# A change to a kernel

A Trainium2 kernel in raw Bass. Each change is traced through the code before it is run; then its result is given, and at the end why.

## The inputs

From the reference program:

~~~python
D_MODEL = 1024
BATCH = 1
SEQ = 256
DEPTH = 2
CTX_LEN = 256
GRID_W = 64
N_MIXERS = 4
ALPHA = (2 * DEPTH) ** 0.25
BETA = (8 * DEPTH) ** -0.25
LN_EPS = 1e-5
ATT_HEADS = 8
ATT_HEAD_DIM = D_MODEL // (2 * ATT_HEADS)
ROPE_THETA = 10000.0
Q_BLOCK = 128
POOL_WINDOWS = (2, 4, 8, 16)
POOL_GROUP = D_MODEL // len(POOL_WINDOWS)
FFT_GROUPS = 4
FFT_GROUP = D_MODEL // FFT_GROUPS
HY_BANDS = 16
HY_EMB = 2 * HY_BANDS + 1
HY_FILTER_HIDDEN = 64
HY_TARGET = 1e-2
HY_FAST = 0.3
HY_SLOW = 1.5
N_EXPERTS = 16
N_GROUPS = 4
EXPERTS_PER_GROUP = N_EXPERTS // N_GROUPS
TOP_K = 2
D_EXPERT = 1024
MOE_BLOCK = 256
kernel_name = "hybrid_diffusion_interleaved_moe_trunk"
_drawn_inputs = setup_inputs
def setup_inputs(seed: int = 0) -> dict:
    key = jax.random.key(seed)
    ks = list(jax.random.split(key, 40))
    f32 = jnp.float32
    def nrm(i, shape, s):
        return jax.random.normal(ks[i], shape, f32) * s
    nA, nB, nC, nD = n_layers_of(0), n_layers_of(1), n_layers_of(2), n_layers_of(3)
    D = D_MODEL
    return {
        "x": nrm(0, (BATCH, SEQ, D), 1.0),
        "c": nrm(1, (BATCH, D), 1.0),
        "ctx": nrm(2, (BATCH, CTX_LEN, D), 1.0),
        "c_ctx": nrm(3, (D,), 1.0),
        "mod_w": nrm(4, (DEPTH, D, 6 * D), 0.3 * D ** -0.5),
        "mod_b": nrm(5, (DEPTH, 6 * D), 0.02),
        "ln_g": 1.0 + nrm(6, (DEPTH, 2, D), 0.02),
        "ln_b": nrm(7, (DEPTH, 2, D), 0.02),
        "attn_wqkv": nrm(8, (nA, D, 3 * D), D ** -0.5),
        "attn_wo": nrm(9, (nA, D, D), BETA * D ** -0.5),
        "attn_lam": nrm(10, (nA, 4, ATT_HEAD_DIM), 0.1),
        "attn_subln": 1.0 + nrm(11, (nA, 2 * ATT_HEAD_DIM), 0.02),
        "pool_w": nrm(12, (nB, len(POOL_WINDOWS), POOL_GROUP, POOL_GROUP), BETA * POOL_GROUP ** -0.5),
        "pool_scale": 1.0 + nrm(13, (nB, D), 0.02),
        "fnet_w": nrm(14, (nC, D, D), BETA * D ** -0.5),
        "fnet_b": nrm(15, (nC, D), 0.02),
        "hy_win": nrm(16, (nD, D, 3 * D), D ** -0.5),
        "hy_bin": nrm(17, (nD, 3 * D), 0.02),
        "hy_conv_w": nrm(18, (nD, 3, 3 * D), 3 ** -0.5),
        "hy_conv_b": nrm(19, (nD, 3 * D), 0.02),
        "hy_f1": nrm(20, (nD, HY_EMB, HY_FILTER_HIDDEN), HY_EMB ** -0.5),
        "hy_fb1": nrm(21, (nD, HY_FILTER_HIDDEN), 0.02),
        "hy_f2": nrm(22, (nD, HY_FILTER_HIDDEN, HY_FILTER_HIDDEN), HY_FILTER_HIDDEN ** -0.5),
        "hy_fb2": nrm(23, (nD, HY_FILTER_HIDDEN), 0.02),
        "hy_f3": nrm(24, (nD, HY_FILTER_HIDDEN, 2 * D), 0.02),
        "hy_freq": 1.0 + nrm(25, (nD, HY_FILTER_HIDDEN), 0.02),
        "hy_skip": nrm(26, (nD, D), 0.1),
        "hy_wo": nrm(27, (nD, D, D), BETA * D ** -0.5),
        "hy_bo": nrm(28, (nD, D), 0.02),
        "router_w": nrm(29, (D, N_EXPERTS), D ** -0.5),
        "router_b": nrm(30, (N_EXPERTS,), 0.01),
        "moe_wg": nrm(31, (DEPTH, N_EXPERTS, D, D_EXPERT), D ** -0.5),
        "moe_wu": nrm(32, (DEPTH, N_EXPERTS, D, D_EXPERT), D ** -0.5),
        "moe_wd": nrm(33, (DEPTH, N_EXPERTS, D_EXPERT, D), BETA * D_EXPERT ** -0.5),
    }
def setup_inputs(seed=0):
    import zlib
    import numpy as np
    out = dict(_drawn_inputs(seed))
    spreads = {}
    factors = {}
    for name, (base, spread) in spreads.items():
        noise = np.random.default_rng([zlib.crc32(name.encode()), seed]).standard_normal(out[name].shape)
        drawn = base * np.exp(spread * noise) if base else spread * noise
        out[name] = __import__('jax').numpy.asarray(drawn.astype(out[name].dtype))
    for name, factor in factors.items():
        out[name] = (out[name] * factor).astype(out[name].dtype)
    return out
~~~

## The kernel

This version passes the check below. Parts that the changes do not touch are left out, as marked.

~~~python
import math
from contextlib import ExitStack
import concourse.bass as bass
from concourse import mybir
F32 = mybir.dt.float32
I32 = mybir.dt.int32
ALU = mybir.AluOpType
ACT = mybir.ActivationFunctionType
AX = mybir.AxisListType.X
P = 128
D = 1024
KT = D // P
TOK = 256
TT = TOK // P
NB = 512
HALF = D // 2
HEADS, HD = 8, 64
HPJ = 4
KEYS = 2 * TOK
KEYT = KEYS // P
NE, NG, EG = 16, 4, 4
SLOTS = 64
DEPTH = 2
ALPHA = (2 * DEPTH) ** 0.25
EPS = 1e-5
LAM_INIT = 0.8 - 0.6 * math.exp(-0.3 * 0)
SCALE = HD ** -0.5
NMOD = 6 * D // NB
SH1, SC1, G1, SH2, SC2, G2 = range(6)
# ... lines 30 to 34 left out
PHASE_A = ([("mod", m) for m in (0, 2, 1, 3)]
# ... lines 36 to 38 left out
EARLY = {("mod", 0): (2, 1), ("mod", 2): (3, 1), ("k", 0): (0, 1), ("mod", 1): (1, 1), ("mod", 3): (6, 1),
         ("q", 0): (1, 2), ("v", 0): (0, 2), ("k", 1): (1, 3), ("q", 1): (0, 3), ("v", 1): (1, 4), ("wo", 0): (0, 4),
         ("wo", 1): (1, 5)}
FREED_BY = {("q", 0): ("mod", 1), ("v", 0): ("k", 0), ("k", 1): ("q", 0), ("q", 1): ("v", 0), ("v", 1): ("k", 1),
            ("wo", 0): ("q", 1), ("wo", 1): ("v", 1)}
SUMS = [(0, m) for m in range(4, NMOD)] + [(1, m) for m in range(NMOD)]
SUMS0 = NMOD - 4
# ... lines 46 to 51 stand in the diff
GROUPS = [(kind, j, t) for j in range(2) for kind, n in (("k", 4), ("q", 2), ("v", 4)) for t in range(n)]
EVAC, _n = [], {"dve": 0, "act": 0}
# ... lines 54 to 59 left out
STEPS = [(j, t, h) for j in range(2) for t in range(TT) for h in range(HPJ)]
NS = len(STEPS)
# ... lines 62 to 71 stand in the diff
C_PICK = C_ROW + 63
C_PLUS = C_PICK + NMOD + 16
C_LT = C_PLUS + 1
C_SUM = C_LT + EG * EG
C_EPS = C_SUM + NE
C_FLAT = C_EPS + 1
C_END = C_FLAT + 1
# ... lines 79 to 98 left out
    half = HD // 2
# ... lines 100 to 117 left out
def trunk(nc, x, c, ctx, c_ctx, mod_w, mod_b, ln_g, ln_b, attn_wqkv, attn_wo, attn_lam, attn_subln,
          pool_w, pool_scale, router_w, router_b, moe_wg, moe_wu, moe_wd, consts, rope, band, out):
    with ExitStack() as st:
# ... lines 121 to 123 left out
        def sem(name):
            if name not in sems:
                sems[name] = st.enter_context(nc.semaphore(name))
            return sems[name]
# ... lines 128 to 132 left out
        cst = sb("cst", C_END)
        rows = [sb(f"rows{i}", NB) for i in range(DEPTH)]
        modp = sb("modp", 2 * NB)
# ... lines 136 to 138 left out
        cols = sb("cols", 472 + 32 + 2)
        stat = sb("stat", 24)
        mv = sb("mv", 6 * TT)
        small = sb("small", 6 * 2 * NE)
# ... lines 143 to 148 left out
        rw = rwa[1]
        both = cols[:, 0:224].rearrange("p (s q m) -> p s q m", s=2, q=4)
        mcol = [both[:, :, :, 0:NMOD], cols[:, 224:320].rearrange("p (s q m) -> p s q m", s=2, q=4)]
        ncol = both[:, :, :, NMOD:]
        hcol = cols[:, 472:504].rearrange("p (w h q c) -> p w h q c", w=2, h=2, q=4)
        pcol = cols[:, 504:506]
        acol = [cols[:, 320 + 16 * n:336 + 16 * n].rearrange("p (s q h) -> p s q h", s=2, q=4) for n in range(3)]
        bcol = [cols[:, 368 + 16 * n:384 + 16 * n].rearrange("p (s q h) -> p s q h", s=2, q=4) for n in range(3)]
        xcol = cols[:, 416:464].rearrange("p (b n q h) -> p b n q h", b=2, n=3, q=4)
        flat = cols[:, 464:472]
        def one(a, k, s=0):
            return a[:, s, k % 4, k // 4:k // 4 + 1]
        def xone(b, n, k):
            return xcol[:, b, n, k % 4, k // 4:k // 4 + 1]
        def slot(s):
            return ring[:, s * UNIT:(s + 1) * UNIT]
# ... lines 165 to 171 left out
        sums = ([modp[:, i * NB:(i + 1) * NB] for i in range(2)] + [extra[:, i * NB:(i + 1) * NB] for i in range(2)]
                + [ring[:, e8 + 2 * D + i * NB:e8 + 2 * D + (i + 1) * NB] for i in range(4)])
# ... lines 174 to 176 left out
        small9 = ring[:, e9 + 2 * D:e9 + 3 * D]
        ybuf = ring[:, e9 + 3 * D:e9 + 4 * D]
        zbuf = [ring[:, e9:e9 + D], small9]
        pr = [work[:, b * 2 * NB:(b + 1) * 2 * NB].rearrange("p (n k) -> p n k", n=2) for b in range(2)]
        att = [tra[:, b * NB:(b + 1) * NB] for b in range(2)]
        aT = [tra[:, (2 + b) * NB:(3 + b) * NB] for b in range(2)]
        oT = [a.rearrange("p (k t) -> p k t", k=KT) for a in (ring[:, e8:e8 + D], tra[:, 0:D])]
# ... lines 184 to 186 left out
        cs = small9[:, 768:1024]
        mx = small[:, 0:4].rearrange("p (b n) -> p b n", b=2)
        nb = small[:, 4:8].rearrange("p (b n) -> p b n", b=2)
        sm = small[:, 8:12].rearrange("p (b n) -> p b n", b=2)
        rs = small[:, 12:16].rearrange("p (b n) -> p b n", b=2)
# ... lines 192 to 199 stand in the diff
        xT8 = work[:, :].rearrange("p (k t) -> p k t", k=KT)
        xg = [tra[:, b * D:(b + 1) * D].rearrange("p (k s) -> p k s", k=KT) for b in range(2)]
# ... lines 202 to 225 left out
            eng.wait_ge(sem("unit_used"), NA + v + 1)
        def early_used(eng, unit):
            eng.wait_ge(sem("unit_used"), A_POS[unit] + 1)
# ... lines 229 to 254 left out
        def further(eng, layer, chunk, body, first=None, end=None):
            eng.wait_ge(sem("routed"), layer + 1)
            chunks = eng.value_load(nchunk[0:1, 0:1], min_val=0, max_val=TOK // SLOTS - 1)
            with eng.If(chunks > 0):
# ... lines 259 to 264 left out
                        body(ci * NE + e, e)
                if end is not None:
# ... lines 267 to 272 stand in the diff
        @block.sync
        def _(sp):
            def load(dst, src, s):
                sp.dma_start(dst, src).then_inc(s, 16)
            load(crow[0:KT], c.rearrange("a (k p) -> (a k) p", p=P), sem("c_loaded"))
            load(crow[KT:2 * KT], c_ctx.rearrange("(k p) -> k p", p=P), sem("c_loaded"))
            load(cst[:, :], consts, sem("consts_loaded"))
            def load_early(unit):
                kind, i = unit
                if unit in FREED_BY:
                    early_used(sp, FREED_BY[unit])
                w, n = {"mod": (mod_w[0], i), "q": (attn_wqkv[0], i), "k": (attn_wqkv[0], 2 + i),
                        "v": (attn_wqkv[0], 4 + i), "wo": (attn_wo[0], i)}[kind]
# ... lines 286 to 298 stand in the diff
                    sp.wait_ge(sem("scores_done"), NS)
                elif v == 4:
                    sp.wait_ge(sem("pv_done"), NS)
                elif v == 5:
                    sp.wait_ge(sem("oT_done"), 2 * TT)
                elif v == 6:
                    sp.wait_ge(sem("mix_done"), 2)
                elif v == 7:
                    normed(sp, 0, 1)
                elif v < RING:
                    sp.wait_ge(sem("unit_used"), NA - RING + v + 1)
# ... lines 310 to 319 left out
            def further_loads(layer):
                def body(n, e):
                    used(sp, first_unit(layer, NE) - 1)
                    sp.wait_ge(sem(f"x{layer}_down"), n + 1)
                    for u in range(EU):
                        w = (moe_wg, moe_wu, moe_wd)[u // 2][layer]
                        src = w[bass.ds(e, 1), (u % 2) * HALF:(u % 2 + 1) * HALF, :].rearrange("e (p k) n -> p (e k) n", p=P)
                        load(slot(u).rearrange("p (k n) -> p k n", k=4), src, sem(f"x{layer}_loaded"))
                further(sp, layer, None, body, end=lambda: sp.wait_ge(sem("further_done"), layer + 1))
            for layer in range(DEPTH):
# ... lines 330 to 332 left out
                if layer == 0:
# ... lines 334 to 337 left out
                    load(slot(s)[:, 2048:2048 + TT * 4 * BAND], band, sem(f"ring_loaded_{s}"))
            for t in range(TT):
                for h in range(2):
                    sp.wait_ge(sem("out_ready"), 2 * t + h + 1)
                    load(out[0, t * P:(t + 1) * P, h * NB:(h + 1) * NB], xn[:, t * D + h * NB:t * D + (h + 1) * NB],
                         sem("stored"))
# ... lines 344 to 359 stand in the diff
                gate = joint[:, g * TOK:(g + 1) * TOK].unsqueeze(1).to_broadcast([P, 2, TOK])
                nc.gpsimd.tensor_tensor(pw[:, g], pw[:, g], gate, ALU.mult).then_inc(sem("pool_gated"), 1)
        @block.tensor
        def _(pe):
            mm = nc.tensor.matmul
            def bank(b, p0=0, p1=P, n0=0, n1=NB):
                return ps[p0:p1, b, n0:n1]
# ... lines 367 to 380 left out
            def turn_tokens(i):
                src = xn[:, i * D:(i + 1) * D] if i < TT else cin[:, i - TT, :]
                for b in range(2):
                    part = 2 * i + b
                    if part == 3:
                        pe.wait_ge(sem("cs_ready"), 2)
                    if part >= 4:
                        pe.wait_ge(sem("hT_copied"), part - 3)
                    turn_blocks(4 + part % 4, src[:, b * NB:(b + 1) * NB]).then_inc(sem("hT_done"), 1)
            def mod_parts(i):
# ... lines 391 to 396 left out
                last.then_inc(sem("unit_used"), 1)
            def mod_columns(i):
                m, bk = PHASE_A[i][1], (2, 3, 6, 7)[i]
                pe.wait_ge(sem("modp_copied"), i + 1)
                for q in range(4):
                    mm(bank(bk, 0, P, 2 * q, 2 * q + 2), sums[i % 2][:, q * P:q * P + P], cst[:, C_TWO:C_TWO + 2],
                       start=True, stop=False, skip_group_check=True)
                    last = mm(bank(bk, 0, P, 2 * q, 2 * q + 2), rows[0][:, q * P:q * P + P], pick(row_at(m), 2),
# ... lines 405 to 411 stand in the diff
                    n = BATCH * b + g
                    j = SUMS[n][1] // 4
                    last = mm(bank(7, 32 * g, 32 * g + 32), cst[:, C_ROW + 31 - j:C_ROW + 63 - j], sums[n % SUM_BUFS],
                              start=n < 4 or SUMS0 <= n < SUMS0 + 4, stop=True, skip_group_check=True)
                last.then_inc(sem("row_done"), 1)
# ... lines 417 to 431 left out
                ins.then_inc(sem("unit_used" if t == (1 if kind == "q" else 3) else "qkv_done"), 1)
# ... lines 433 to 479 left out
                    pe.wait_ge(sem("exp_done"), 2 * (s if s < 10 else s - 1))
# ... lines 481 to 485 left out
            def turn_probs(s):
                pe.wait_ge(sem("att_ready"), s + 1)
                if s:
                    pe.wait_ge(sem("aT_copied"), s)
                turn_blocks(4, att[s % 2]).then_inc(sem("aT_done"), 1)
            def values(s):
                j, t, h = STEPS[s]
                hh = HPJ * j + h
                pe.wait_ge(sem("aT_copied"), s + 1)
                out_of_psum(9 if j == 0 else 19)
                if s:
                    pe.wait_ge(sem("o_copied"), s)
                for k in range(KEYT):
                    last = mm(bank(5, 0, P, 0, P), aT[s % 2][:, k * P:k * P + P], vv[:, k, hh * P:hh * P + P],
                              start=(k == 0), stop=(k == KEYT - 1))
                last.then_inc(sem("pv_done"), 1)
            prev = 9
# ... lines 503 to 509 stand in the diff
                wo = early(("wo", h))
                pe.wait_ge(sem("oT_copied"), 2 * (t + 1))
# ... lines 512 to 524 stand in the diff
                before = [n for n in range(i) if JOB_BANK[n] == bk]
                if before:
                    pe.wait_ge(sem("job_out"), before[-1] + 1)
                what = JOBS[i]
# ... lines 529 to 541 stand in the diff
                    for h in range(2):
# ... lines 543 to 559 stand in the diff
                    prev = i
                if 10 + s in BATCH_AT:
# ... lines 562 to 574 stand in the diff
            pe.wait_ge(sem("aT_copied"), NS)
            pe.wait_ge(sem("o_copied"), NS)
# ... lines 577 to 583 stand in the diff
                    mm(bank(bk), ident, cst[:, 0:NB], start=True, stop=True, skip_group_check=True)
            def open_sums(t, k, start):
                to = bank(2 * t + k // 4)
                to = to.rearrange("p (f k) -> p k f", k=4) if start else to.rearrange("p (k f) -> p k f", k=4)
                return mm(to[:, k % 4, :], xT8[:, k, t * P:t * P + P], ident, start=start and k % 4 == 0, stop=True,
                          skip_group_check=True)
            def route(layer):
# ... lines 591 to 596 left out
                        keep_clock(NT_BANK[2], 3)
                keep_clock(0, 1)
                pe.wait_ge(sem("nT_act"), 2 * (layer + 1))
                pe.wait_ge(sem("nT_dve"), 2 * (layer + 1))
                pe.wait_ge(sem("rw_ready"), 2)
                for r in range(2):
                    for g in range(4):
                        k = 4 * r + g
                        last = mm(bank(4, 32 * g, 32 * g + 32, 0, TOK), rwa[layer][:, 32 * k:32 * k + 32],
                                  nT[:, k, :], start=(r == 0), stop=(r == 1), skip_group_check=True)
# ... lines 607 to 612 left out
                for k in range(KT):
                    pe.wait_ge(sem("xT8_act"), (KT + 4) * layer + k + 1)
# ... lines 615 to 617 left out
                tri, every = cst[:, C_TRI:C_TRI + P], cst[:, C_ONE:C_ONE + P]
# ... lines 619 to 660 left out
            def expert(layer, e):
# ... lines 662 to 666 left out
                for b in range(2):
                    for n in range(2):
                        if e2 == 0 and (b, n) == (0, 1):
                            pe.wait_ge(sem("xg_copied"), 4 * (gq + 2 * pr_ + 2))
                        two_halves(4 + b, x_in, ring_unit(v + 2 * b + n), 4 * n).then_inc(sem("unit_used"), 1)
                if pr_ + 1 < PAIRS:
                    pe.wait_ge(sem("sgat_ready"), PAIRS * layer + pr_ + 2)
                    gather(6, e2).then_inc(sem("gather_done"), 1)
# ... lines 675 to 680 stand in the diff
                    turn_weights().then_inc(sem("sw_turned"), 1)
# ... lines 682 to 684 left out
                elif layer == DEPTH - 1:
# ... lines 686 to 691 stand in the diff
                def body(n, e):
# ... lines 693 to 753 left out
                            last.then_inc(sem("unit_used"), 1)
# ... lines 755 to 774 left out
        def _(act):
            def bank(b, n0=0, n1=NB):
                return ps[:, b, n0:n1]
            def load(dst, src, s):
# ... lines 779 to 785 stand in the diff
            load(rb[:, 0:NE], router_b.partition_broadcast(P), "router_loaded")
# ... lines 787 to 826 left out
            def copy_turned(g):
                if g in QK_N:
                    kind, j, t = GROUPS[g]
                    act.wait_ge(sem("qkT_done"), QK_N[g] + 1)
                    src = bank(6).rearrange("p (h t) -> p h t", h=HPJ)
# ... lines 832 to 837 left out
            nc.scalar.activation(lam[:, 2:4], lam[:, 0:2], ACT.Exp).then_inc(sem("lam_exp"), 1)
# ... lines 839 to 843 left out
            def heads_std(t):
                act.wait_ge(sem("ss_ready"), t + 1)
                nc.scalar.activation(ors[:, t, :], ss[:, t, :], ACT.Sqrt).then_inc(sem("ostd_ready"), 1)
# ... lines 847 to 854 stand in the diff
                        evacuate(i)
                        copy_turned(prev)
                        prev = i
# ... lines 858 to 866 stand in the diff
                if s >= 3:
                    j, t, h = STEPS[s - 3]
                    hh = HPJ * j + h
                    act.wait_ge(sem("pv_done"), s - 2)
# ... lines 871 to 882 stand in the diff
                nc.scalar.activation(m_[:, 3:4], m_[:, 1:2], ACT.Sqrt, bias=cst[:, C_EPS:C_EPS + 1])\
                    .then_inc(sem("std_ready"), 1)
            def norm(n, t, h):
# ... lines 886 to 888 left out
                src = zbuf[t][:, h * NB:(h + 1) * NB] if n == 0 else bank(2 * t + h)
                to, src = in_order(n, xn[:, t * D + h * NB:t * D + (h + 1) * NB], src)
                nc.scalar.activation(to, src, ACT.Identity, bias=m_[:, 4:5], scale=m_[:, 2:3]).then_inc(sem("norm_act"), 1)
# ... lines 892 to 962 left out
        def _(dve):
            v_ = nc.vector
            chain = [0]
            def link(ins):
                chain[0] += 1
                ins.then_inc(sem("dve_chain"), 1)
                dve.wait_ge(sem("dve_chain"), chain[0])
            def bank(b, n0=0, n1=NB):
                return ps[:, b, n0:n1]
# ... lines 972 to 982 left out
                    .then_inc(sem("cs_ready"), 1)
# ... lines 984 to 988 left out
            for i in range(4):
                m = PHASE_A[i][1]
                early_used(dve, PHASE_A[i])
                if i >= 2:
                    dve.wait_ge(sem("hcols_done"), i - 1)
                v_.tensor_copy(sums[i % 2], bank((0, 1, 4, 5)[i])).then_inc(sem("modp_copied"), 1)
                dve.wait_ge(sem("hcols_done"), i + 1)
                v_.tensor_scalar(hcol[:, m // 2, m % 2], bank((2, 3, 6, 7)[i], 0, 8).rearrange("p (q c) -> p q c", q=4),
                                 1.0 if m // 2 == SC1 else 0.0, None, ALU.add).then_inc(sem("hcol_ready"), 1)
                if i % 2 == 1:
                    dve.wait_ge(sem("hcol_ready"), i + 1)
# ... lines 1000 to 1020 stand in the diff
                r_ = rows[layer][:, :]
                total = v_.scalar_tensor_tensor(out=r_, in0=r_, scalar=cst[:, C_PLUS:C_PLUS + 1], in1=bank(7), op0=ALU.add,
                                                op1=ALU.add)
                if layer == 1:
                    dve.wait_ge(sem("pscale_loaded"), 32)
                    link(total)
                    total = v_.tensor_tensor(r_, r_, pscale, ALU.mult)
                total.then_inc(sem("rows_ready"), 1)
            dve.wait_ge(sem("attn_small_loaded"), 48)
            lv = lamb.rearrange("p (a b n) -> p a b n", a=2, b=2)
# ... lines 1031 to 1037 stand in the diff
                kind, j, t = GROUPS[g]
                n = QK_N[g]
# ... lines 1040 to 1045 left out
                src = bank(acc_bank(g))
# ... lines 1047 to 1053 left out
                for a in range(2):
                    for b in range(2):
                        last = v_.tensor_tensor(dst[:, :, a, b, :], view[:, :, a, 1 - b, :],
                                                sn[:, a, b, :].unsqueeze(1).to_broadcast([P, heads, q4]), ALU.mult)
                link(last)
# ... lines 1059 to 1074 stand in the diff
                what, src = JOBS[i], bank(JOB_BANK[i])
                kind, _, w = what.partition("_")
                if kind == "g1":
                    h = int(w)
                    v_.tensor_copy(gate1[:, h * NB:(h + 1) * NB], src).then_inc(sem("job_out"), 1)
                elif kind == "gt":
                    v_.tensor_copy(gt[int(w)], src).then_inc(sem("job_out"), 1)
# ... lines 1082 to 1109 stand in the diff
                v_.tensor_tensor(four(rwa[layer]), four(rw), a_, ALU.mult).then_inc(sem("rw_ready"), 1)
            dve.wait_ge(sem("lam_exp"), 1)
            link(v_.tensor_tensor(lam[:, 4:5], lam[:, 3:4], lam[:, 2:3], ALU.subtract))
            link(v_.tensor_scalar(lam[:, 5:6], lam[:, 4:5], -LAM_INIT, None, ALU.add))
            for s in range(NS + 1):
# ... lines 1115 to 1117 left out
                if s < NS:
                    b = s % 2
                    dve.wait_ge(sem("scores_done"), s + 1)
                    link(v_.tensor_reduce(mx[:, b, :], ps[:, score_bank(s):score_bank(s) + 2, :], AX, ALU.max))
                    v_.tensor_scalar(nb[:, b, :], mx[:, b, :], -SCALE, None, ALU.mult).then_inc(sem("nb_ready"), 1)
# ... lines 1123 to 1146 stand in the diff
                link(v_.reciprocal(m_[:, 2:3], m_[:, 3:4]))
                v_.scalar_tensor_tensor(out=m_[:, 4:5], in0=m_[:, 0:1], scalar=-1.0, in1=m_[:, 2:3], op0=ALU.mult,
# ... lines 1149 to 1153 left out
            def norm(n, src):
                m_ = mv[:, 6:12]
                dve.wait_ge(sem("rstd_ready"), TT * n + 2)
                to, src = in_order(n, xn[:, D + NB:2 * D], src)
                v_.tensor_scalar(to, src, m_[:, 0:1], m_[:, 2:3], ALU.subtract, ALU.mult)\
                    .then_inc(sem("norm_dve"), 1)
            def attention_norm():
                for t in range(TT):
                    for h in range(2):
                        c0, c1 = h * NB, (h + 1) * NB
# ... lines 1164 to 1221 left out
                dve.wait_ge(sem("router_loaded"), 48)
# ... lines 1223 to 1273 left out
            def expert(layer, e):
# ... lines 1275 to 1288 left out
                v_.tensor_copy(work[:, NB:2 * NB], bank(7)).then_inc(sem("hTt_copied"), 1)
                if e + 1 < NE:
# ... lines 1291 to 1296 stand in the diff
                def chunk(ci):
                    ci_now[0] = ci
# ... lines 1299 to 1359 left out
~~~

## The check

Each version is built for the chip and then run in the instruction-level simulator with its race detector on. The run must end, and the outputs must be finite and agree with the reference within bounds. A version can fail by a data race, a semaphore race, a deadlock, NaN or inf, wrong values, a read of memory that it has not written, or a refusal by the build. The simulator fills memory that was never written with NaN and refuses most reads of bytes that still belong to an earlier tile. The race detector takes semaphore waits and drains, with what follows from them, as order. Queue order serves between TensorE's matmuls and transposes, except in the row-tile case below; on another engine it does not order a compute instruction's write after an earlier compute instruction's read, whatever the distance. It also counts as data races, when nothing orders them, two engines on one PSUM bank and 32-partition quadrant, reads included; two matmuls from different row tiles of one tiling mode into one bank and quadrant; and two Pool instructions in which different Q7 cores both read or both write the same 16 partitions, the cores being counted from each operand's start partition. A wait on an engine's compute instruction covers its earlier compute instructions. Most reads of SBUF or PSUM bytes last written under another tensor's name are refused, padding included.

## Change 1, to the kernel above

~~~diff
--- before.py
+++ after.py
@@ -46,6 +46,10 @@
 NSUM = len(SUMS)
 SUM_BUFS = 8
 BATCH = 4
+POOLED = (1, 3, 5, 8, 11, 13, 16, 18)
+DIRECT = [n for n in range(NSUM) if n not in POOLED]
+DIRECT_AT = {2: 0, 3: 2, 6: 4, 7: 6, 8: 7, 9: 9, 12: 10, 13: 12, 16: 14, 17: 15, 18: 17, 19: 19}
+LOADS = [0, ("q", 0), 2, ("v", 0), 4, ("k", 1), 6, 7, 9, ("q", 1), 10, 12, ("v", 1), 14, ("wo", 0), 15, 17, 19, ("wo", 1)]
 POOL_UNIT = NE * EU
 LAYER_BASE = [0, POOL_UNIT + 1]
 PAIRS = NE // 2
@@ -62,10 +66,12 @@
 FILL = {s: [] for s in range(NS + 3)}
 for _s in range(10):
     FILL[_s].append(("g", 10 + _s))
-BATCH_AT = {6: 0, 10: 1, 14: 2, 18: 3, 21: 4}
-JOBS = ("cols_0", "g1_0", "g1_1", "cols_1", "gt_0", "joint_0", "joint_1", "rpart", "gt_1")
-JOB_AT = {10: (0,), 11: (1,), 12: (2,), 13: (3, 4), 14: (5, 6), 15: (7, 8)}
-JOB_BANK = (6, 6, 6, 7, 6, 6, 7, 6, 7)
+BATCH_AT = {6: 0, 11: 1, 15: 2, 19: 3, 21: 4}
+JOBS = ("cols_0", "g1_0", "g1_1", "gt_0", "rpart_0", "cols_2", "cols_1", "joint_0", "joint_1", "rpart_1", "gt_1")
+JOB_AT = {10: (0,), 11: (1,), 12: (2,), 13: (3,), 14: (4,)}
+JOB_BANK = (6, 6, 6, 7, 6, 7, 7, 7, 7, 7, 7)
+EARLY_JOBS = 5
+LATE_JOB = {e: EARLY_JOBS + e - 1 for e in range(1, 7)}
 C_ID, C_TRI, C_ONE, C_IOTA = (P * i for i in range(4))
 C_TWO = 4 * P
 C_ROW = C_TWO + 2
@@ -192,8 +198,9 @@
         rl = small[:, 16:18]
         ss = small[:, 32:48].rearrange("p (t h) -> p t h", t=TT)
         lam = small[:, 48:56]
+        lead = small[:, 80:96].rearrange("p (t h) -> p t h", t=TT)
         ors = small[:, 64:80].rearrange("p (t h) -> p t h", t=TT)
-        subln = small9[:, 640:768]
+        subln = small9[:, 640:641]
         crow, csig = work[0:2 * KT, 0:P], work[0:2 * KT, P:2 * P]
         nT = tra[:, :].rearrange("p (k t) -> p k t", k=KT)
         poolT = tra[:, :].rearrange("p (k t) -> p k t", k=KT)
@@ -267,6 +274,11 @@
                     end()
         def columns(w, n):
             return w[:, n * NB:(n + 1) * NB].rearrange("(k p) n -> p k n", p=P)
+        def sum_stage(s, half):
+            return slot(s)[:, half * 2048:half * 2048 + 2048].rearrange("p (k n) -> p k n", k=4)
+        def sum_source(n, half):
+            layer, m = SUMS[n]
+            return columns(mod_w[layer], m)[:, 4 * half:4 * half + 4, :]
         def acc_bank(g):
             return g if g < 4 else g % 2
         block = st.enter_context(nc.Block())
@@ -286,13 +298,25 @@
                 s, _ = EARLY[unit]
                 load(slot(s).rearrange("p (k n) -> p k n", k=KT), columns(w, n), sem(f"early_loaded_{s}"))
             load(xn[:, :].rearrange("p (t n) -> p t n", t=TT), x[0].rearrange("(t p) n -> p t n", p=P), sem("x_loaded"))
-            for unit in EARLY:
+            for unit in (("mod", 0), ("mod", 2), ("k", 0), ("mod", 1), ("mod", 3)):
                 load_early(unit)
                 if unit == ("mod", 2):
                     load(cin, ctx[0].rearrange("(t p) n -> p t n", p=P), sem("ctx_loaded"))
+            early_used(sp, ("mod", 0))
+            for unit in LOADS:
+                if isinstance(unit, tuple):
+                    load_early(unit)
+                    continue
+                for half in range(2):
+                    i = 2 * DIRECT.index(unit) + half
+                    if i >= 2:
+                        sp.wait_ge(sem("half_summed"), i - 1)
+                    load(sum_stage(2, half), sum_source(unit, half), sem(f"direct_loaded_{half}"))
             def slot_free(v):
-                if v < 2:
-                    sp.wait_ge(sem("summed"), NSUM - 1 + v)
+                if v == 0:
+                    sp.wait_ge(sem("half_summed"), 2 * len(DIRECT))
+                elif v == 1:
+                    sp.wait_ge(sem("pool_summed"), len(POOLED))
                 elif v == 2:
                     early_used(sp, ("v", 1))
                 elif v == 3:
@@ -344,16 +368,39 @@
             sp.wait_ge(sem("stored"), 16 * 2 * TT)
         @block.gpsimd
         def _(pool):
-            for n, (layer, m) in enumerate(SUMS):
-                s = 2 + n % 2
-                if n < 2:
-                    pool.wait_ge(sem("unit_used"), s - 1)
-                    pool.wait_ge(sem("early_loaded_6"), 16)
+            gp = nc.gpsimd
+            chain = [0]
+            def link(ins):
+                chain[0] += 1
+                ins.then_inc(sem("pool_chain"), 1)
+                pool.wait_ge(sem("pool_chain"), chain[0])
+            def load_half(i):
+                pool.dma_start(sum_stage(3, i % 2), sum_source(POOLED[i // 2], i % 2)).then_inc(sem(f"pooled_loaded_{i % 2}"), 16)
+            early_used(pool, ("mod", 2))
+            pool.wait_ge(sem("early_loaded_6"), 16)
+            for i in range(2):
+                load_half(i)
+            pool.wait_ge(sem("cs_ready"), 2)
+            for i in range(2 * len(POOLED)):
+                n, half = POOLED[i // 2], i % 2
+                pool.wait_ge(sem(f"pooled_loaded_{half}"), 16 * (i // 2 + 1))
+                if half == 0 and n >= SUM_BUFS:
+                    pool.wait_ge(sem("row_done"), (n - SUM_BUFS) // BATCH + 1)
+                w, acc = sum_stage(3, half), sums[n % SUM_BUFS]
+                for k in range(4):
+                    kk = 4 * half + k
+                    last = gp.tensor_scalar(w[:, k, :], w[:, k, :], cs[:, 32 * kk:32 * kk + 1], None, ALU.mult)
+                link(last)
+                link(gp.tensor_tensor(w[:, 0:2, :], w[:, 0:2, :], w[:, 2:4, :], ALU.add))
+                if half == 0:
+                    link(gp.tensor_tensor(acc, w[:, 0, :], w[:, 1, :], ALU.add))
                 else:
-                    pool.wait_ge(sem("summed"), n - 1)
-                pool.dma_start(slot(s).rearrange("p (k n) -> p k n", k=KT), columns(mod_w[layer], m))\
-                    .then_inc(sem(f"sum_loaded_{n % 2}"), 16)
-            pool.wait_ge(sem("job_out"), len(JOBS))
+                    link(gp.tensor_tensor(w[:, 0, :], w[:, 0, :], w[:, 1, :], ALU.add))
+                    gp.tensor_tensor(acc, acc, w[:, 0, :], ALU.add).then_inc(sem("pool_summed"), 1)
+                    pool.wait_ge(sem("pool_summed"), i // 2 + 1)
+                if i + 2 < 2 * len(POOLED):
+                    load_half(i + 2)
+            pool.wait_ge(sem("job_out"), JOBS.index("joint_1") + 1)
             pool.wait_ge(sem("pool_loaded"), 16)
             pw = slot(ring_slot(POOL_UNIT)[0])[:, 0:2048].rearrange("p (g k n) -> p g k n", g=4, k=2)
             for g in range(4):
@@ -405,7 +452,8 @@
                               start=False, stop=True, skip_group_check=True)
                 last.then_inc(sem("hcols_done"), 1)
             def row_batch(b):
-                pe.wait_ge(sem("summed"), BATCH * b + BATCH)
+                pe.wait_ge(sem("half_summed"), 2 * sum(n < BATCH * (b + 1) for n in DIRECT))
+                pe.wait_ge(sem("pool_summed"), sum(n < BATCH * (b + 1) for n in POOLED))
                 if b == SUMS0 // BATCH:
                     pe.wait_ge(sem("rows_ready"), 1)
                 for g in range(4):
@@ -503,7 +551,7 @@
             def turn_heads(t):
                 pe.wait_ge(sem("o_normed"), t + 1)
                 if t == 0:
-                    pe.wait_ge(sem("job_out"), len(JOBS))
+                    pe.wait_ge(sem("job_out"), EARLY_JOBS)
                 for b in range(2):
                     turn_blocks((6, 4)[t] + b, osb[:, t, b * NB:(b + 1) * NB]).then_inc(sem("oT_done"), 1)
             def project(t, h):
@@ -512,13 +560,11 @@
                 for k in range(KT):
                     last = mm(bank(2 * t + h), oT[t][:, k, :], wo[:, k, :], start=(k == 0), stop=(k == KT - 1))
                 last.then_inc(sem("unit_used" if t else "mix_done"), 1)
-            def columns_of(bk, src, n):
-                c0 = 0
-                for every in (src[:, :].rearrange("p (q f) -> p q f", q=4), src[:, :].rearrange("p (f q) -> p q f", q=4)):
-                    for q in range(4):
-                        last = mm(bank(bk, 0, P, c0, c0 + n), every[:, q, :], cst[:, C_PICK:C_PICK + n], start=True, stop=True,
-                                  skip_group_check=True)
-                        c0 += n
+            def columns_of(bk, src, s_, n, c0):
+                every = src[:, :].rearrange(("p (q f) -> p q f", "p (f q) -> p q f")[s_], q=4)
+                for q in range(4):
+                    last = mm(bank(bk, 0, P, c0 + q * n, c0 + q * n + n), every[:, q, :], cst[:, C_PICK:C_PICK + n],
+                              start=True, stop=True, skip_group_check=True)
                 return last
             def job(i):
                 bk = JOB_BANK[i]
@@ -529,13 +575,19 @@
                 if i == 0:
                     pe.wait_ge(sem("qkT_copied"), len(QK))
                     pe.wait_ge(sem("rows_ready"), 1)
+                elif what == "gt_0":
+                    pe.wait_ge(sem("rows_ready"), 2)
                 kind, _, n = what.partition("_")
                 if kind == "g1":
                     last = mm(bank(bk), pick(row_at(2 * G1 + int(n))), rows[0][:, :], start=True, stop=True)
-                elif kind == "cols":
-                    if n == "1":
-                        pe.wait_ge(sem("rows_ready"), 2)
-                    last = columns_of(bk, rows[int(n)], (NMOD + 16, NMOD)[int(n)])
+                elif what == "cols_0":
+                    last = columns_of(bk, rows[0], 1, NMOD + 16, 0)
+                elif what == "cols_2":
+                    last = columns_of(bk, rows[0], 0, NMOD + 16, 0)
+                elif what == "cols_1":
+                    pe.wait_ge(sem("rows_ready"), 2)
+                    columns_of(bk, rows[1], 0, NMOD, 0)
+                    last = columns_of(bk, rows[1], 1, NMOD, 4 * NMOD)
                 elif kind == "joint":
                     last = mm(bank(bk), pick(row_at(2 * G1 + int(n))), rows[1][:, :], start=True, stop=True)
                 elif kind == "gt":
@@ -543,17 +595,17 @@
                         last = mm(bank(bk, SLOTS * h, SLOTS * h + SLOTS), pick(row_at(2 * G2 + h), SLOTS), rows[int(n)][:, :],
                                   start=True, stop=True, skip_group_check=True)
                 else:
-                    pe.wait_ge(sem("cols_ready"), 1)
+                    layer = int(n)
+                    pe.wait_ge(sem("cols_ready"), layer + 1)
                     pe.wait_ge(sem("router_loaded"), 48)
                     pe.wait_ge(sem("rw_padded"), 1)
-                    for layer in range(DEPTH):
-                        for r in range(2):
-                            for g in range(4):
-                                k = 4 * r + g
-                                last = mm(bank(bk, 32 * g, 32 * g + 32, layer, layer + 1), rw[:, 32 * k:32 * k + 32],
-                                          one(bcol[2 * layer], k, 1), start=(r == 0), stop=(r == 1), skip_group_check=True)
+                    for r in range(2):
+                        for g in range(4):
+                            k = 4 * r + g
+                            last = mm(bank(bk, 32 * g, 32 * g + 32, 0, 1), rw[:, 32 * k:32 * k + 32],
+                                      one(bcol[2 * layer], k, 1), start=(r == 0), stop=(r == 1), skip_group_check=True)
                 last.then_inc(sem("job_done"), 1)
-            for s in range(NS + 3):
+            for s in range(NS + 1):
                 for kind, i in FILL[s]:
                     group(i)
                     turn(prev)
@@ -562,13 +614,19 @@
                     row_batch(BATCH_AT[10 + s])
                 if s < NS:
                     scores(s)
-                if 2 <= s < NS + 2:
-                    turn_probs(s - 2)
-                if s >= 3:
-                    values(s - 3)
                 if s == NS:
+                    turn_probs(NS - 2)
+                    values(NS - 3)
+                    turn_probs(NS - 1)
+                    values(NS - 2)
+                    values(NS - 1)
                     turn_heads(0)
                     project(0, 0)
+                elif s < NS:
+                    if s >= 2:
+                        turn_probs(s - 2)
+                    if s >= 3:
+                        values(s - 3)
                 for i in JOB_AT.get(s, ()):
                     job(i)
             project(0, 1)
@@ -577,7 +635,7 @@
             turn_heads(1)
             for h in range(2):
                 project(1, h)
-            pe.wait_ge(sem("job_out"), len(JOBS))
+            pe.wait_ge(sem("job_out"), EARLY_JOBS)
             NT_BANK = (4, 6, 5, 7)
             def keep_clock(bk, n):
                 for _ in range(n):
@@ -675,6 +733,8 @@
                 elif layer == DEPTH - 1:
                     last_row(6, 10 + e2).then_inc(sem("lng_spread"), 1)
                 pe.wait_ge(sem("h_ready"), q + 1)
+                if layer == 0 and e - 1 in LATE_JOB:
+                    pe.wait_ge(sem("job_out"), LATE_JOB[e - 1] + 1)
                 turn_hidden().then_inc(sem("hT_turned"), 1)
                 if e + 1 < NE:
                     pe.wait_ge(sem("ssc_ready"), q + 2)
@@ -686,6 +746,8 @@
                     pe.wait_ge(sem("lng_copied"), e2 + 1)
                 for n in range(2):
                     two_halves(6, h_tile, ring_unit(v + 4 + n), 4 * n).then_inc(sem("unit_used"), 1)
+                if layer == 0 and e in LATE_JOB:
+                    job(LATE_JOB[e])
                 pe.wait_ge(sem("ys_ready"), q + 1)
                 scatter(swT[e % 2]).then_inc(sem("scattered"), 1)
             def further_experts(layer):
@@ -779,7 +841,7 @@
                 act.dma_start(dst, src).then_inc(sem(s), 16)
             load(small9[:, 0:256], rope, "attn_small_loaded")
             load(lamb, attn_lam[0].rearrange("a b -> (a b)").partition_broadcast(P), "attn_small_loaded")
-            load(subln, attn_subln[0].partition_broadcast(P), "attn_small_loaded")
+            load(subln, attn_subln.rearrange("a n -> n a"), "attn_small_loaded")
             for b in range(2):
                 load(rw[:, P * b:P * b + P].rearrange("p (k n) -> p k n", k=4)[:, :, 0:NE],
                      router_w[HALF * b:HALF * b + HALF, :].rearrange("(p k) n -> p k n", p=P), "router_loaded")
@@ -847,8 +909,10 @@
             def copy_heads(t):
                 for b in range(2):
                     act.wait_ge(sem("oT_done"), 2 * t + b + 1)
-                    nc.scalar.copy(oT[t][:, 4 * b:4 * b + 4, :],
-                                   bank((6, 4)[t] + b).rearrange("p (k t) -> p k t", k=4)).then_inc(sem("oT_copied"), 1)
+                    if t == b == 0:
+                        act.wait_ge(sem("subln_ready"), 1)
+                    nc.scalar.activation(oT[t][:, 4 * b:4 * b + 4, :], bank((6, 4)[t] + b).rearrange("p (k t) -> p k t", k=4),
+                                         ACT.Copy, scale=subln).then_inc(sem("oT_copied"), 1)
             for s in range(NS + 3):
                 for kind, i in FILL[s]:
                     if kind == "g":
@@ -858,9 +922,10 @@
                 if s < NS:
                     act.wait_ge(sem("nb_ready"), s + 1)
                     for n in range(2):
+                        j, t, h = STEPS[s]
+                        total = lead[:, t, HPJ * j + h:HPJ * j + h + 1] if n == 0 else sm[:, s % 2, 1:2]
                         nc.scalar.activation(pr[s % 2][:, n, :], bank(score_bank(s) + n), ACT.Exp,
-                                             bias=nb[:, s % 2, n:n + 1], scale=SCALE,
-                                             accum_out=sm[:, s % 2, n:n + 1]).then_inc(sem("exp_done"), 1)
+                                             bias=nb[:, s % 2, n:n + 1], scale=SCALE, accum_out=total).then_inc(sem("exp_done"), 1)
                 if 2 <= s < NS + 2:
                     act.wait_ge(sem("aT_done"), s - 1)
                     nc.scalar.copy(aT[s % 2], bank(4)).then_inc(sem("aT_copied"), 1)
@@ -871,12 +936,9 @@
                     nc.scalar.activation(bank(5, P, 2 * P), bank(5, 0, P), ACT.Square,
                                          accum_out=ss[:, t, hh:hh + 1]).then_inc(sem("o_squared"), 1)
                     nc.scalar.copy(osb[:, t, hh * P:hh * P + P], bank(5, 0, P)).then_inc(sem("o_copied"), 1)
-                if s == NS - 1:
-                    heads_std(0)
-                if s == NS:
-                    copy_heads(0)
-            heads_std(1)
-            copy_heads(1)
+            for t in range(TT):
+                heads_std(t)
+                copy_heads(t)
             def std(n, t):
                 act.wait_ge(sem("var_ready"), TT * n + t + 1)
                 m_ = mv[:, 6 * t:6 * t + 6]
@@ -1000,21 +1062,23 @@
                     dve.wait_ge(sem("hT_copied"), 2 * TT)
                     lat_half(i // 2)
             def unit_sum(n):
-                dve.wait_ge(sem(f"sum_loaded_{n % 2}"), 16 * (n // 2 + 1))
                 if n >= SUM_BUFS:
                     dve.wait_ge(sem("row_done"), (n - SUM_BUFS) // BATCH + 1)
-                w = slot(2 + n % 2).rearrange("p (k n) -> p k n", k=KT)
-                acc = sums[n % SUM_BUFS]
+                acc, u = sums[n % SUM_BUFS], DIRECT.index(n)
                 for k in range(KT):
-                    ck = cs[:, 32 * k:32 * k + 1]
+                    half = k // 4
+                    if k % 4 == 0:
+                        dve.wait_ge(sem(f"direct_loaded_{half}"), 16 * (u + 1))
+                    w, ck = sum_stage(2, half)[:, k % 4, :], cs[:, 32 * k:32 * k + 1]
                     if k == 0:
-                        ins = v_.tensor_scalar(acc, w[:, 0, :], ck, None, ALU.mult)
+                        ins = v_.tensor_scalar(acc, w, ck, None, ALU.mult)
                     else:
-                        ins = v_.scalar_tensor_tensor(out=acc, in0=w[:, k, :], scalar=ck, in1=acc, op0=ALU.mult,
-                                                      op1=ALU.add)
-                    if k < KT - 1:
+                        ins = v_.scalar_tensor_tensor(out=acc, in0=w, scalar=ck, in1=acc, op0=ALU.mult, op1=ALU.add)
+                    if k % 4 == 3:
+                        ins.then_inc(sem("half_summed"), 1)
+                        dve.wait_ge(sem("half_summed"), 2 * u + half + 1)
+                    else:
                         link(ins)
-                ins.then_inc(sem("summed"), 1)
             def rows_sum(layer):
                 dve.wait_ge(sem("row_done"), (SUMS0, NSUM)[layer] // BATCH)
                 dve.wait_ge(sem(f"rows_loaded_{layer}"), (6, 4)[layer] * 16)
@@ -1031,7 +1095,7 @@
             link(v_.tensor_tensor(ltmp.rearrange("p (a n) -> p a n", a=2), lv[:, :, 0, :], lv[:, :, 1, :], ALU.mult))
             v_.tensor_reduce(lam[:, 0:2], ltmp.rearrange("p (a n) -> p a n", a=2), AX, ALU.add)\
                 .then_inc(sem("lam_sums"), 1)
-            link(v_.tensor_scalar(subln, subln, 1.0 - LAM_INIT, None, ALU.mult))
+            v_.tensor_scalar(subln, subln, 1.0 - LAM_INIT, None, ALU.mult).then_inc(sem("subln_ready"), 1)
             def evacuate(g):
                 if EVAC[g][0] != "dve":
                     return
@@ -1059,16 +1123,19 @@
                 v_.tensor_tensor(nat[n % 2], rtmp[0], rtmp[1], ALU.add).then_inc(sem("qkv_out_dve"), 1)
             for g in range(10):
                 evacuate(g)
-                unit_sum(g)
+                if g in DIRECT_AT:
+                    unit_sum(DIRECT_AT[g])
             def norm_heads(t):
                 dve.wait_ge(sem("o_copied"), NS - (TT - 1 - t) * HPJ)
                 dve.wait_ge(sem("o_squared"), NS - (TT - 1 - t) * HPJ)
-                v_.tensor_scalar(ss[:, t, :], ss[:, t, :], 1.0 / P, EPS, ALU.mult, ALU.add).then_inc(sem("ss_ready"), 1)
+                link(v_.scalar_tensor_tensor(out=lead[:, t, :], in0=lead[:, t, :], scalar=EPS, in1=lead[:, t, :], op0=ALU.mult,
+                                             op1=ALU.mult))
+                v_.scalar_tensor_tensor(out=ss[:, t, :], in0=ss[:, t, :], scalar=1.0 / P, in1=lead[:, t, :], op0=ALU.mult,
+                                        op1=ALU.add).then_inc(sem("ss_ready"), 1)
                 dve.wait_ge(sem("ostd_ready"), t + 1)
                 link(v_.reciprocal(ors[:, t, :], ors[:, t, :]))
                 o3 = osb[:, t, :].rearrange("p (h n) -> p h n", h=HEADS)
-                link(v_.tensor_tensor(o3, o3, ors[:, t, :].unsqueeze(2).to_broadcast([P, HEADS, P]), ALU.mult))
-                v_.tensor_tensor(o3, o3, subln.unsqueeze(1).to_broadcast([P, HEADS, P]), ALU.mult)\
+                v_.tensor_tensor(o3, o3, ors[:, t, :].unsqueeze(2).to_broadcast([P, HEADS, P]), ALU.mult)\
                     .then_inc(sem("o_normed"), 1)
             def job_out(i):
                 dve.wait_ge(sem("job_done"), i + 1)
@@ -1082,28 +1149,34 @@
                 elif kind == "joint":
                     h = int(w)
                     v_.tensor_copy(joint[:, h * NB:(h + 1) * NB], src).then_inc(sem("job_out"), 1)
-                elif what == "cols_0":
-                    v_.tensor_copy(cols[:, 0:224], src[:, 0:224]).then_inc(sem("job_out"), 1)
-                elif what == "cols_1":
-                    v_.tensor_copy(cols[:, 224:320], src[:, 0:96]).then_inc(sem("job_out"), 1)
+                elif kind == "cols":
+                    c0, n = {"0": (112, 112), "2": (0, 112), "1": (224, 96)}[w]
+                    v_.tensor_copy(cols[:, c0:c0 + n], src[:, 0:n]).then_inc(sem("job_out"), 1)
                     dve.wait_ge(sem("job_out"), i + 1)
-                    for n, (layer, sc, sh) in enumerate(((0, SC2, SH2), (1, SC1, SH1), (1, SC2, SH2))):
-                        g, b = (ncol[:, :, :, 8 * w + 2 * n:8 * w + 2 * n + 2] for w in range(2))
-                        sc_, sh_ = (mcol[layer][:, :, :, 2 * w:2 * w + 2] for w in (sc, sh))
-                        v_.tensor_tensor(acol[n], g, sc_, ALU.mult)
-                        link(v_.tensor_tensor(bcol[n], b, sc_, ALU.mult))
-                        link(v_.tensor_tensor(bcol[n], bcol[n], sh_, ALU.add))
-                        s_ = 0 if n == 1 else 1
-                        v_.tensor_scalar(xcol[:, 0, n], g[:, s_], ALPHA, None, ALU.mult)
-                        link(v_.tensor_scalar(xcol[:, 1, n], b[:, s_], ALPHA, None, ALU.mult))
-                    v_.tensor_scalar(flat, bcol[1][:, 0].rearrange("p q h -> p h q"), cst[:, C_FLAT:C_FLAT + 1], None,
-                                     ALU.mult).then_inc(sem("cols_ready"), 1)
-                    dve.wait_ge(sem("router_loaded"), 48)
-                    scaled_router(0)
+                    if w == "0":
+                        norm_columns(0, 0, SC2, SH2, 1).then_inc(sem("cols_ready"), 1)
+                        dve.wait_ge(sem("cols_ready"), 1)
+                        dve.wait_ge(sem("router_loaded"), 48)
+                        scaled_router(0)
+                    elif w == "1":
+                        link(norm_columns(1, 1, SC1, SH1, 0))
+                        v_.tensor_scalar(flat, bcol[1][:, 0].rearrange("p q h -> p h q"), cst[:, C_FLAT:C_FLAT + 1], None,
+                                         ALU.mult)
+                        norm_columns(2, 1, SC2, SH2, 1).then_inc(sem("cols_ready"), 1)
                 else:
-                    dve.wait_ge(sem("router_loaded"), 48)
-                    v_.tensor_copy(pcol, src[:, 0:2]).then_inc(sem("job_out"), 1)
-                    scaled_router(1)
+                    layer = int(w)
+                    v_.tensor_copy(pcol[:, layer:layer + 1], src[:, 0:1]).then_inc(sem("job_out"), 1)
+                    if layer == 1:
+                        dve.wait_ge(sem("cols_ready"), 2)
+                        scaled_router(1)
+            def norm_columns(n, layer, sc, sh, s_):
+                g, b = (ncol[:, s_, :, 8 * w + 2 * n:8 * w + 2 * n + 2] for w in range(2))
+                sc_, sh_ = (mcol[layer][:, s_, :, 2 * w:2 * w + 2] for w in (sc, sh))
+                v_.tensor_tensor(acol[n][:, s_], g, sc_, ALU.mult)
+                link(v_.tensor_tensor(bcol[n][:, s_], b, sc_, ALU.mult))
+                link(v_.tensor_tensor(bcol[n][:, s_], bcol[n][:, s_], sh_, ALU.add))
+                v_.tensor_scalar(xcol[:, 0, n], g, ALPHA, None, ALU.mult)
+                return v_.tensor_scalar(xcol[:, 1, n], b, ALPHA, None, ALU.mult)
             def scaled_router(layer):
                 four = lambda a: a[:, :].rearrange("p (h q n) -> p h q n", h=2, q=4)
                 a_ = acol[2 * layer][:, 1].rearrange("p q h -> p h q").unsqueeze(3).to_broadcast([P, 2, 4, 32])
@@ -1123,24 +1196,24 @@
                 if s:
                     b = (s - 1) % 2
                     dve.wait_ge(sem("exp_done"), 2 * s)
-                    link(v_.reciprocal(rs[:, b, :], sm[:, b, :]))
-                    link(v_.tensor_tensor(rl[:, b:b + 1], rs[:, b, 1:2], lam[:, 5:6], ALU.mult))
-                    link(v_.tensor_scalar(pr[b][:, 1, :], pr[b][:, 1, :], rl[:, b:b + 1], None, ALU.mult))
+                    j, t, h = STEPS[s - 1]
+                    link(v_.reciprocal(rs[:, b, 1:2], sm[:, b, 1:2]))
+                    link(v_.scalar_tensor_tensor(out=rl[:, b:b + 1], in0=rs[:, b, 1:2], scalar=lead[:, t, HPJ * j + h:HPJ * j + h + 1],
+                                                 in1=lam[:, 5:6], op0=ALU.mult, op1=ALU.mult))
                     if s >= 3:
                         dve.wait_ge(sem("aT_done"), s - 2)
-                    v_.scalar_tensor_tensor(out=att[b], in0=pr[b][:, 0, :], scalar=rs[:, b, 0:1], in1=pr[b][:, 1, :],
+                    v_.scalar_tensor_tensor(out=att[b], in0=pr[b][:, 1, :], scalar=rl[:, b:b + 1], in1=pr[b][:, 0, :],
                                             op0=ALU.mult, op1=ALU.add).then_inc(sem("att_ready"), 1)
-                if 10 + s < NSUM:
-                    unit_sum(10 + s)
+                if 10 + s in DIRECT_AT:
+                    unit_sum(DIRECT_AT[10 + s])
                 if s == 3:
                     rows_sum(0)
                 if s == 12:
                     rows_sum(1)
                 for i in JOB_AT.get(s, ()):
                     job_out(i)
-                if s == NS - 1:
-                    norm_heads(0)
-            norm_heads(1)
+            for t in range(TT):
+                norm_heads(t)
             def deviation(n, t):
                 m_ = mv[:, 6 * t:6 * t + 6]
                 dve.wait_ge(sem("std_ready"), TT * n + t + 1)
@@ -1291,6 +1364,8 @@
                     weights_out(q + 1)
                 used(dve, v + 5)
                 v_.tensor_tensor(ysb, bank(6), gt[layer], ALU.mult).then_inc(sem("ys_ready"), 1)
+                if layer == 0 and e in LATE_JOB:
+                    job_out(LATE_JOB[e])
             def further_experts(layer):
                 x_ = f"x{layer}_"
                 ci_now = [0]
~~~

### Trace

**Step 1. The hunks in order.**
- Tables: `POOLED` (8 units), `DIRECT` (12), `DIRECT_AT`, `LOADS`, new `BATCH_AT`, 11 jobs with banks, and `LATE_JOB`.
- `small`: `lead` at columns 80:96. `subln` shrinks to one column.
- `sum_stage` and `sum_source`: half units of 2048 columns in a ring slot.
- sync: direct halves into slot 2, semaphores `direct_loaded_0/1`, throttled by `half_summed`. `slot_free(0/1)` waits on `half_summed` and `pool_summed`.
- gpsimd: loads pooled halves into slot 3, scales and adds them, and writes `sums[n % 8]`. Semaphores are `pool_chain`, `pooled_loaded_0/1` and `pool_summed`.
- tensor: `row_batch` waits, split column jobs, a shorter score loop, late jobs inside `expert`.
- scalar: `subln` as a scale, `lead` as accumulator output, heads after the loop.
- vector: half sums, new head normalisation, job outputs split, `norm_columns`, late `job_out`.

**Step 2. `lead`.** `small` has 6·2·16 = 192 columns. `lead` takes 80:96 and `ors` takes 64:80, so the printed views are disjoint. ScalarE writes all 16 (t, head) columns over the 16 steps, and `norm_heads` reads them after `exp_done` was waited up to 32. The algebra agrees: the head output is scaled by the leading sum L, the second coefficient becomes lam·L/sum2, and adding EPS·L² to the mean square restores the same normalised value.

**Step 3. Direct loads.** `DIRECT` = 0, 2, 4, 6, 7, 9, 10, 12, 14, 15, 17, 19. Half i=0 and half 1 wait only for `("mod", 0)` to be used. Half 2 waits `half_summed >= 1`, half 3 waits 2, and half 23 waits 22. Each parity has its own semaphore. VectorE waits `16 * (u + 1)` before reading, so no second DMA of one parity is in flight. For u=11 the wait is 192, and twelve loads of 16 give 192.

**Step 4. Can the sync queue lock up?** `("q", 0)` follows unit 0. Unit 2 needs unit 0 summed at group 2, which uses k 0. `("v", 0)` comes next and is needed at group 6. Unit 4 needs unit 2 summed at group 3. `("k", 1)` needs group 5 and is wanted at group 10. Units 6, 7 and 9 follow sums at 6, 7 and 8. `("v", 1)` needs group 13, after unit 10 is summed at 12. Unit 19 needs 17 summed at 18, and `("wo", 1)` needs group 19. Every wait points backwards.

**Step 5. Row batches.** Batch 0 needs 4 halves (units 0, 2) and 2 pooled (1, 3). Batch 1 needs 10 and 3; batch 2 needs 14 and 5; batch 3 needs 20 and 6; batch 4 needs 24 and 8. Unit 10 is summed at 12, before batch 2 at 15. Unit 15 is summed at 17, before batch 3 at 19. Unit 19 is summed at 19, before batch 4 at 21. Buffer reuse from n=8 waits `(n - 8) // 4 + 1`; for n=16 that is 3, batch 2, which PE issues without needing unit 16. No cycle appears.

**Step 6. Pool arithmetic in slot 3.** Four `tensor_scalar` calls write different blocks, and `link(last)` covers them. The two-block add and the single add are each linked, and the accumulator add is linked in half 0 and waited for through `pool_summed` in half 1. All operands span the same 128 partitions in SBUF, so each Q7 core stays on its own 16. `load_half(i + 2)` comes after the link or the `pool_summed` wait. Slot 3 is free through `early_used(pool, ("mod", 2))`. The staging is ordered.

**Step 7. Who owned the accumulator before?** The first pooled unit is n=1, so `acc = sums[1]`, which is `modp[:, NB:2*NB]`. Units below 8 skip the `row_done` wait. The same bytes serve phase A: VectorE runs `v_.tensor_copy(sums[i % 2], bank((0, 1, 4, 5)[i]))` for i = 1 and i = 3, and PE's `mod_columns(i)` reads `sums[i % 2]` as its stationary operand. Before the change every sum was written by VectorE after that loop and after its `hcols_done >= 4` wait. Does Pool now hold an equivalent wait?

**Step 8. Pool's waits before its first write of `sums[1]`.** They are:
- `unit_used` for `("mod", 2)`, which is phase A entry i=1. It says nothing about i=3.
- `early_loaded_6 >= 16`, the arrival of the mod 3 weights. PE has yet to use them.
- `cs_ready >= 2`.
- `pooled_loaded_0 >= 16`, a DMA that Pool itself issued after the first two waits.
- its own `pool_chain` values 1 and 2.

**Step 9. Could `cs_ready` come late enough?** PE's `turn_tokens` waits `cs_ready >= 2` before part 3. VectorE, at odd i in the phase A loop, waits `hT_copied >= 2 * TT` = 4 before `lat_half(i // 2)`, and four copies need part 3 turned. At i=1 that wait already needs `cs_ready` at 2. The i=3 copy into `sums[1]` stands after it. So `cs_ready >= 2` is met before the copy and before PE's read of it, and gives Pool no edge from either.

**Step 10. An edge the other way?** VectorE's i=3 copy waits `early_used(dve, ("mod", 3))` and `hcols_done >= 2`. PE's `mod_columns(3)` waits `modp_copied >= 4`. None depends on a Pool increment; `pool_summed` is first waited for in `row_batch`. So `gp.tensor_tensor(acc, w[:, 0, :], w[:, 1, :], ALU.add)` is unordered with both the VectorE write and the PE read. The Trainium skill's architecture page says engines run in parallel and meet only through semaphores. If Pool wins, its half sum is also overwritten.

**Step 11. Unit 3 and the rest.** `sums[3]` lies in `extra`, whose other users are left out. Unit 5 lies in e8. Neither can be judged here.

**Step 12. `small9` reuse.** Pool reads `cs` until `pool_summed` reaches 8. Batch 4 waits for that, and PE's later projections precede `zbuf[1]`. The reads of `subln` precede `oT_copied`, which `project(1, h)` waits on. Ordered.

**Step 13. Jobs.** Jobs 0 to 4 run at s=10 to 14. `gt_0` in bank 7 waits `rows_ready >= 2`, so the rows have left that bank. Late jobs 5 to 10 all use bank 7 in experts 1 to 6, and the next expert's `turn_hidden` waits for `job_out`. Pool waits for 9, `joint_1`. No cycle appears in the printed lines.

**Step 14. Weighing.** The printed loads and counts progress without a lock. The unordered access to `sums[1]` is missing an edge on every schedule and occurs in phase A, before any output. The forecast is a data race between Pool's first accumulator write and the phase A copy or matmul read of the same half of `modp`.

Verdict before the run: it fails with a data race (chance of passing: 6 in 100).

### Result

The version failed with a data race.

~~~text
RaceCondition: Single-core race (core 0)
WRITE(modp) without proper synchronization with prior op READ(modp) which is PE instruction #42, but this WRITE is only synchronized with PE instructions through #41.
Prior Instruction I-884 :  PE Matmult wait:S[modp_copied]>=2 out=[dt.float32@ps_set+1536:[[4096, 128], [1, 2]]] in=[dt.float32@cst_set+512:[[640, 128], [1, 2]], dt.float32@modp_set+512:[[1024, 128], [1, 128]]] start_tensor_calc=True stop_tensor_calc=False tile_size=(128, 128) tile_position=(0, 0) 
Current Instruction I-639 :  PL TensorTensor wait:S[pool_chain]>=2 out=[dt.float32@modp_set+512:[[1024, 128], [1, 512]]] in=[dt.float32@ring_set+12288:[[40960, 128], [1, 512]], dt.float32@ring_set+12800:[[40960, 128], [1, 512]]] op=AluOpType.add  update:S[pool_chain]++1
~~~

## Trying a fix

Steps 7 to 10 found this. I-639 is Pool's add into `sums[1]` (`modp` from 512, `pool_chain` at 2); I-884, PE #42, is a `mod_columns` read at i=1, behind `modp_copied` at 2. Pool needs `hcols_done` at 4, since i=3 reuses the half.

~~~diff
--- before.py
+++ after.py
@@ -382,4 +382,5 @@
                 load_half(i)
             pool.wait_ge(sem("cs_ready"), 2)
+            pool.wait_ge(sem("hcols_done"), 4)
             for i in range(2 * len(POOLED)):
                 n, half = POOLED[i // 2], i % 2
~~~

The fourth `hcols_done` follows both phase A reads of `sums[1]`, and PE had waited for `modp_copied` at 4, so VectorE's copies are ordered too. Phase A needs nothing from Pool, so no cycle arises, and both staging loads still start early. Later pooled buffers are protected by `row_done`. The open risk is earlier users of `extra` and the e8 region for units 3 and 5, in left-out lines, or a fault later in this large change. Chance of passing: 66 in 100.

The patched version deadlocked.

~~~text
DeadlockException: Deadlock detected!
simulate(): machine quiescent with 52 timeline(s) still parked — deadlock:
  core 0 I-145: parked on SemWait { wait: SyncWait { sync_type: semaphore, id: 109, ant_name: Some("unit_used"), wait_mode: sem_ge_imm, wait_value: Some(13), wait_reg: None }, receive_overhead_ns: 0 }
  core 0 I-1645: parked on DeviceAcquire { device: Engine { engine: PE, component: WAIT_STAGE }, role: OTHER, parts: DeviceParts { mask: 65535, mode: 0 } }
  core 0 I-1645: parked on SemWait { wait: SyncWait { sync_type: semaphore, id: 175, ant_name: Some("rw_ready"), wait_mode: sem_ge_imm, wait_value: Some(2), wait_reg: None }, receive_overhead_ns: 29 }
  core 0 I-1646: parked on DeviceAcquire { device: Engine { engine: PE, component: WAIT_STAGE }, role: OTHER, parts: DeviceParts { mask: 65535, mode: 0 } }
[cut]
~~~

### A second try, on top of the first

The first race is gone; a deadlock that it hid now shows. I-1645 on PE is parked on `rw_ready` at 2, the wait in `route`. I-145 waits for `unit_used` at 13, one past the 12 units in `EARLY`, so no expert unit has been used. The rest is cut. `job_out` of `cols_0` calls `scaled_router(0)` and gives count 1. Count 2 comes from `scaled_router(1)`, now called for `rpart_1`, job 9. `LATE_JOB` puts job 9 in expert 5 of layer 0, which PE reaches only after `route(0)`. The change moved that call late and left the wait at 2. `route(layer)` reads only `rwa[layer]`, so it needs `layer + 1`. Calling `scaled_router(1)` early instead would overwrite `rw`, which is `rwa[1]`, before `rpart_1` reads it.

~~~diff
--- before.py
+++ after.py
@@ -658,5 +658,5 @@
                 pe.wait_ge(sem("nT_act"), 2 * (layer + 1))
                 pe.wait_ge(sem("nT_dve"), 2 * (layer + 1))
-                pe.wait_ge(sem("rw_ready"), 2)
+                pe.wait_ge(sem("rw_ready"), layer + 1)
                 for r in range(2):
                     for g in range(4):
~~~

Layer 0 then needs only the count made by job 0, and layer 1 still needs both. The second increment follows PE's job 9, hence follows the layer 0 wait, so it is no semaphore race. PE, the printed `job_out` waits and Pool's wait for 9 form no further cycle. The risk is left-out waits written for all columns being ready early, or left-out uses of bank 7 beside the late jobs. Chance of passing: 70 in 100.

The patched version passed the check.

The run confirms that both waits together pass the check; the run after the first try shows the race gone with the first wait alone. The patched version was not run on a chip. The patch cures both faults. It gives up the overlap of Pool's first scaling with the end of phase A: the wait could stand just before the first write of `sums[1]`. That `route(0)` precedes expert 5, and that `route` reads only `rwa[layer]`, rested partly on left-out lines.

## Why change 1 failed

The deciding rule is in the message, and the Trainium skill's architecture page agrees: engines meet only through semaphores, and unsynced access to one memory is a real hazard. Before the change VectorE wrote every sum, after its own `hcols_done` wait for 4. The change gave `sums[1]` to Pool without such a wait. A chip could therefore read or keep wrong modulation data, though no run here shows that timing.

The second fault has its own rule: a wait for a count can pass only if no increment that it needs depends, directly or through another engine, on work that stands behind the wait. Here VectorE's second `rw_ready` increment depends on PE's job 9, which stands behind PE's wait in `route(0)`.

The trace in hindsight. Steps 7 to 10 decided it: right buffer, right writer, missing edge. The pair reported is at i=1: the first wait in step 8 does not cover the matmuls of `mod_columns(1)` either.

Step 13's "No cycle appears in the printed lines" missed the printed `rw_ready` wait in `route`, and step 14's "progress without a lock" fell with it. The race hid that deadlock in the failing version; the run after the first try showed it, and the patched version is free of it.

Step 11 left `sums[3]` and unit 5 open on left-out lines; the patched version's run reports no race there.

To carry over. When sums move to another engine, list every earlier reader and writer of each destination buffer and find the new engine's own wait that covers them. When a job is moved later, check every consumer that waits for its full count.
